# A change to a kernel

A Trainium2 kernel in Tile for eight cores. Each change is traced through the code before it is run; then its result is given, and at the end why.

## The inputs

From the reference program:

~~~python
D_MODEL = 1024
BATCH = 1
SEQ = 2048
DEPTH = 1
SB_HEAD_DIM = 64
SB_WIDTH = D_MODEL // 2
SB_HEADS = SB_WIDTH // SB_HEAD_DIM
GLA_HEADS = 4
GLA_WIDTH = D_MODEL - SB_WIDTH
GLA_DV = GLA_WIDTH // GLA_HEADS
GLA_DK = GLA_DV // 2
GLA_KEY_WIDTH = GLA_HEADS * GLA_DK
GLA_GATE_RANK = 16
GLA_GATE_NORMALIZER = 16.0
GLA_CHUNK = 64
Q_BLOCK = 128
D_FF = 2816
CONV_WIDTH = 3
EPS = 1e-6
IN_SPLITS = (SB_WIDTH, SB_WIDTH, SB_WIDTH,
             GLA_KEY_WIDTH, GLA_KEY_WIDTH, GLA_WIDTH,
             GLA_GATE_RANK, GLA_WIDTH)
IN_COLS = sum(IN_SPLITS)
kernel_name = "hybrid_stickbreak_gla_convffn"
_drawn_inputs = setup_float32
def setup_float32(seed: int = 0) -> dict:
    key = jax.random.key(0)
    ks = jax.random.split(key, 16)
    nrm = lambda k, shape, s: jax.random.normal(k, shape, dtype=jnp.float32) * s
    gain = lambda k, shape: 1.0 + 0.02 * jax.random.normal(k, shape, dtype=jnp.float32)
    return {
        "x": nrm(ks[0], (BATCH, SEQ, D_MODEL), 1.0),
        "attn_norm_g": gain(ks[1], (DEPTH, D_MODEL)),
        "w_in": nrm(ks[2], (DEPTH, D_MODEL, IN_COLS), D_MODEL ** -0.5),
        "w_gate_up": nrm(ks[3], (DEPTH, GLA_GATE_RANK, GLA_KEY_WIDTH), GLA_GATE_RANK ** -0.5),
        "b_gate_up": nrm(ks[4], (DEPTH, GLA_KEY_WIDTH), 0.1),
        "sb_out_g": gain(ks[5], (DEPTH, SB_WIDTH)),
        "gla_out_g": gain(ks[6], (DEPTH, GLA_WIDTH)),
        "w_out": nrm(ks[7], (DEPTH, D_MODEL, D_MODEL), D_MODEL ** -0.5),
        "ffn_norm_g": gain(ks[8], (DEPTH, D_MODEL)),
        "w_ffn_up": nrm(ks[9], (DEPTH, D_MODEL, 2 * D_FF), D_MODEL ** -0.5),
        "conv_w": nrm(ks[10], (DEPTH, CONV_WIDTH, 2 * D_FF), CONV_WIDTH ** -0.5),
        "conv_b": nrm(ks[11], (DEPTH, 2 * D_FF), 0.01),
        "w_ffn_down": nrm(ks[12], (DEPTH, D_FF, D_MODEL), D_FF ** -0.5),
        "final_norm_g": gain(ks[13], (D_MODEL,)),
    }
def setup_float32(seed=0):
    import zlib
    import numpy as np
    out = dict(_drawn_inputs(seed))
    spreads = {}
    factors = {'b_gate_up': 3.629,
     'sb_out_g': 4.625,
     'gla_out_g': 7.774,
     'ffn_norm_g': 4.874,
     'conv_b': 8.0,
     'final_norm_g': 2.743}
    for name, (base, spread) in spreads.items():
        noise = np.random.default_rng([zlib.crc32(name.encode()), seed]).standard_normal(out[name].shape)
        drawn = base * np.exp(spread * noise) if base else spread * noise
        out[name] = __import__('jax').numpy.asarray(drawn.astype(out[name].dtype))
    for name, factor in factors.items():
        out[name] = (out[name] * factor).astype(out[name].dtype)
    return out
def setup_inputs():
    return {k: jnp.asarray(v).astype(jnp.bfloat16) for k, v in setup_float32(0).items()}
~~~

## The kernel

This version passes the check below. Lines that stand in the diff are not repeated here, as marked.

~~~python
import numpy as np
import ml_dtypes
import concourse.bass as bass
from concourse import mybir
F32 = mybir.dt.float32
BF16 = mybir.dt.bfloat16
F16 = mybir.dt.float16
ALU = mybir.AluOpType
ACT = mybir.ActivationFunctionType
S = 2048
D = 1024
FF = 2816
NI = FF // 128
NA = 9
# ... lines 15 to 21 stand in the diff
    ident = np.eye(128, dtype=np.float32)
    u = np.arange(128)[:, None]
    s = np.arange(128)[None, :]
    strict = (u < s).astype(np.float32)
    gla = ((u <= s) & (u // 64 == s // 64)).astype(np.float32)
    lo = np.zeros((128, 128), np.float32)
    lo[:64, :] = 1.0
    ones = np.ones((128, 128), np.float32)
    gla4 = np.tile(gla, (1, 4))
    scan = np.tile((np.arange(512) % 64 != 0).astype(np.float32)[None, :], (128, 1))
# ... lines 32 to 41 stand in the diff
        nc.inline_tensor(ch, name="cst_h"),
        nc.inline_tensor(sel, name="cst_sel"),
    )
def kernel(tc, ins, outs):
    nc = tc.nc
    x = ins["x"]
    out = outs[0]
    pid = nc.partition_id()
    hh = pid // 2
    cb_d, ch_d, sel_d = _consts(nc)
    pers = tc.alloc_tile_pool(name="pers", bufs=1)
# ... lines 53 to 64 stand in the diff
    ones_b = cb[:, 384:512]
# ... lines 66 to 76 stand in the diff
    w_in = ins["w_in"]
# ... lines 78 to 140 stand in the diff
    lrT = p1.tile([16, 8, 128], BF16, name="lrT")
    nc.vector.tensor_copy(lrT[:], plr[:])
    pgw = psum([128, 8, 64], F32, "mm", 2)
# ... lines 144 to 170 stand in the diff
    def up_load(dst, i0, n, k, eng):
        return eng.dma_start(
            out=dst[:, k, :, :],
            in_=w_up[0, k * 128:(k + 1) * 128, :].rearrange("p (h c) -> p h c", h=2)[:, :, i0 * 128:(i0 + n) * 128],
        )
    gate_inst = None
    late = []
    stgA = p2.tile([88, 128], BF16, name="stgA")
    stgB = p2.tile([96, 128], BF16, name="stgB")
    nc.sync.dma_start(out=stgA[:], in_=ins["conv_w"][0, 0:2, :].rearrange("t (r p) -> (t r) p", p=128))
    nc.sync.dma_start(out=stgB[0:44, :], in_=ins["conv_w"][0, 2, :].rearrange("(r p) -> r p", p=128))
# ... lines 182 to 220 stand in the diff
        p = proj(256)
        xm = W.tile([128, 512], F32, name="xm", tag="xm", bufs=1)
        xr = W.tile([64, 512], F32, name="xr", tag="xr", bufs=1)
        nc.vector.tensor_scalar(xm[:], p[:], bgf[:], -40.0, ALU.add, ALU.max)
        nc.vector.tensor_scalar(xr[:], p[0:64, :], bgf[0:64, :], -40.0, ALU.add, ALU.min)
        ogs = W.tile([128, 512], BF16, name="ogs", tag="ogs", bufs=1)
        nc.vector.tensor_scalar(ogs[64:128, :], p[64:128, :], goutf[64:128, :], None, ALU.mult)
        nc.scalar.activation(xm[:], xm[:], ACT.Exp, scale=-1.0)
        nc.scalar.activation(xm[:], xm[:], ACT.Ln, bias=1.0)
        sig = W.tile([128, 512], BF16, name="sig", tag="sig", bufs=1)
        nc.scalar.activation(sig[64:128, :], xm[64:128, :], ACT.Exp, scale=-1.0)
        sog = W.tile([128, 512], BF16, name="sog", tag="sog", bufs=2)
        nc.vector.tensor_tensor(sog[64:128, :], ogs[64:128, :], sig[64:128, :], ALU.mult)
        nc.vector.scalar_tensor_tensor(xr[:], xr[:], 40.0, xm[0:64, :], ALU.add, ALU.subtract)
        bb = W.tile([64, 512], F32, name="bb", tag="bb", bufs=1)
        nc.vector.tensor_tensor_scan(bb[:], m_scan[0:64, :], xr[:], 0.0, ALU.mult, ALU.add)
        eb = W.tile([128, 512], F32, name="eb", tag="eb", bufs=1)
        nc.scalar.activation(eb[0:64, :], bb[:], ACT.Exp, scale=1.0 / 16)
        nc.scalar.activation(eb[64:128, :], bb[:], ACT.Exp, scale=-1.0 / 16)
        nc.vector.tensor_copy(dec[:, 8 * c:8 * c + 8], eb[0:64, 63:512:64])
        p = proj(128)
        nc.vector.scalar_tensor_tensor(qd[0:64, cs], p[0:64, :], 0.125, eb[0:64, :], ALU.mult, ALU.mult)
        nc.vector.tensor_tensor(kiT[0:64, cs], p[64:128, :], eb[64:128, :], ALU.mult)
# ... lines 244 to 266 stand in the diff
        pa = psum([128, 4, 128], F32, "g", 1)
        for t in range(4):
            b0 = c * 512 + t * 128
            nc.tensor.matmul(pa[:, t, :], kiT[:, b0:b0 + 128], qd[:, b0:b0 + 128], start=True, stop=True)
        am = W.tile([128, 4, 128], BF16, name="am", tag="am", bufs=1)
        nc.vector.tensor_tensor(am[:].rearrange("p a b -> p (a b)"), pa[:].rearrange("p a b -> p (a b)"), m_gla4, ALU.mult)
        po = psum([128, 512], F32, "g", 1)
        for t in range(4):
            nc.tensor.matmul(
                po[:, t * 128:(t + 1) * 128], vn[:, 4 * c + t, 64:192], am[:, t, :],
                start=(t == 0), stop=False, skip_group_check=True,
            )
            for a in range(2):
                n = 8 * c + 2 * t + a
                if n == 0:
                    continue
                q0 = t * 128 + a * 64
                nc.tensor.matmul(
                    po[:, q0:q0 + 64],
                    Pv[:, n, :, :].rearrange("p a b -> p (a b)"),
                    qd[:, c * 512 + q0:c * 512 + q0 + 64],
# ... lines 288 to 308 stand in the diff
                nc.vector.scalar_tensor_tensor(e[:, q0:q0 + 128], e[:, q0:q0 + 128], ECLAMP, m_strict, ALU.min, ALU.mult)
                if q0 + 128 < 512:
                    nc.vector.tensor_scalar(e[:, q0 + 128:], e[:, q0 + 128:], ECLAMP, None, ALU.min)
            else:
                nc.vector.tensor_scalar(e[:], e[:], ECLAMP, None, ALU.min)
            sp = W.tile([128, 512], F16, name="sp", tag="sp", bufs=3)
            nc.scalar.activation(sp[:, q0:], e[:, q0:], ACT.Ln, bias=1.0)
            L = psum([128, 512], F32, "L", 2)
            last = R is None
            nc.tensor.matmul(L[:, q0:], tri_h, sp[:, q0:], start=True, stop=last, skip_group_check=True)
            r0 = q0 + 128 if i >= 0 else 0
            if not last:
                nc.tensor.matmul(L[:, r0:], ones_h, R[:, r0:], start=False, stop=True, skip_group_check=True)
            if j > 0:
                Rn = W.tile([128, 512], F16, name="R", tag="R", bufs=3)
                if i >= 0:
                    nc.vector.tensor_copy(Rn[:, q0:q0 + 128], sp[:, q0:q0 + 128])
# ... lines 326 to 332 stand in the diff
            w = W.tile([128, 512], BF16, name="ww", tag="ww", bufs=3)
            nc.vector.tensor_tensor(w[:, q0:], e[:, q0:], g[:, q0:], ALU.mult)
            nc.tensor.matmul(
                pO[:, q0:], vn[:, j, 0:128], w[:, q0:], start=(j == 4 * c + 3), stop=(j == 0), skip_group_check=True
            )
        osq = W.tile([64, 512], BF16, name="osq", tag="osq", bufs=1)
        nc.scalar.activation(osq[:], pO[0:64, :], ACT.Square)
# ... lines 340 to 355 stand in the diff
            for k in range(8):
                late.append(up_load(wuA, 0, NA, k, nc.sync))
    for ld in late:
        tc.add_manual_dep(
# ... lines 360 to 394 stand in the diff
            out=wd[:, q * 11:(q + 1) * 11, :],
# ... lines 396 to 481 stand in the diff
    pers.release()
~~~

## The check

Each version is built for the chip and then run in the instruction-level simulator with its race detector on. The run must end, and the outputs must be finite and agree with the reference within bounds. A version can fail by a data race, a semaphore race, a deadlock, NaN or inf, wrong values, a read of memory that it has not written, or a refusal by the build. The simulator fills memory that was never written with NaN and refuses most reads of bytes that still belong to an earlier tile. Tile gives a tile its slot at its first write; tiles of one tag take their slots in the order in which the code first writes them, while other ready work may be reordered; a deadlock over slots is found when the kernel is built.

## Change 1, to the kernel above

~~~diff
--- before.py
+++ after.py
@@ -15,7 +15,8 @@
 EPS = 1e-6
 GROUPS = [list(range(8))]
 ECLAMP = 1e19
-TW = 258
+TW = 264
+NE = 6
 def input_shard_spec():
     return {}
 def _consts(nc):
@@ -32,10 +33,13 @@
     cb = np.concatenate([ident, strict, lo, ones, gla4, scan], 1).astype(ml_dtypes.bfloat16)
     tri = (u >= s).astype(np.float32)
     ch = np.concatenate([tri, ones], 1).astype(np.float16)
-    sel = np.zeros((8, 16, 2), np.float32)
-    for r in range(1, 8):
-        sel[r, 2 * r, 0] = 1.0
-        sel[r, 2 * r + 1, 1] = 1.0
+    sel = np.zeros((8, 22, 8), np.float32)
+    for r in range(8):
+        for j in range(2):
+            if r > 0:
+                sel[r, 2 * r + j, j] = 1.0
+            for c in range(1, 4):
+                sel[r, 14 + 2 * c + j, 2 * c + j] = 1.0
     sel = sel.astype(ml_dtypes.bfloat16)
     return (
         nc.inline_tensor(cb, name="cst_bf"),
@@ -53,12 +57,21 @@
     p2 = tc.alloc_tile_pool(name="p2", bufs=1)
     p1 = tc.alloc_tile_pool(name="p1", bufs=1, side="right")
     ps = tc.alloc_tile_pool(name="ps", bufs=1, space=bass.MemoryType.PSUM)
+    nc.scalar.preload_act_table_set("natural_log_exp_and_others")
+    cb = pers.tile([128, 1536], BF16, name="cb")
     xn = pers.tile([128, 2, D], BF16, name="xn")
-    for t in range(2):
-        eng = nc.sync if t == 0 else nc.scalar
-        eng.dma_start(out=xn[:, t, :], in_=x[0, bass.ds(pid * 256 + t * 128, 128), :])
-    cb = pers.tile([128, 1536], BF16, name="cb")
-    nc.sync.dma_start(out=cb[:], in_=cb_d[:, :])
+    def xload(c, eng):
+        eng.dma_start(
+            out=xn[(c % 2) * 64:(c % 2) * 64 + 64, c // 2, :],
+            in_=x[0, bass.ds(pid * 64 + c * 512, 64), :],
+        )
+    stg0 = p1.tile([8, 128], BF16, name="stg0")
+    xload(0, nc.sync)
+    xload(1, nc.scalar)
+    nc.sync.dma_start(out=cb[:, 0:128], in_=cb_d[:, 0:128])
+    nc.scalar.dma_start(out=stg0[:], in_=ins["attn_norm_g"][0, :].rearrange("(r p) -> r p", p=128))
+    xload(2, nc.sync)
+    xload(3, nc.scalar)
     ident = cb[:, 0:128]
     m_strict = cb[:, 128:256]
     ones_lo = cb[:, 256:384]
@@ -66,11 +79,8 @@
     m_gla4 = cb[:, 512:1024]
     m_scan = cb[:, 1024:1536]
     ch = pers.tile([128, 256], F16, name="ch")
-    nc.scalar.dma_start(out=ch[:], in_=ch_d[:, :])
     tri_h = ch[:, 0:128]
     ones_h = ch[:, 128:256]
-    stg0 = p1.tile([8, 128], BF16, name="stg0")
-    nc.sync.dma_start(out=stg0[:], in_=ins["attn_norm_g"][0, :].rearrange("(r p) -> r p", p=128))
     w1 = p1.tile([128, 8, 512], BF16, name="w1")
     wlr = p1.tile([128, 8, 16], BF16, name="wlr")
     wg = p1.tile([16, 64], BF16, name="wg")
@@ -78,63 +88,74 @@
     def wcol(dst, off, n, eng):
         eng.dma_start(out=dst, in_=w_in[0, :, bass.ds(off, n)].rearrange("(k p) c -> p k c", p=128))
     wcol(w1[:, :, 0:64], pid * 64, 64, nc.sync)
-    wcol(w1[:, :, 64:128], pid * 64 + 512, 64, nc.scalar)
+    wcol(w1[:, :, 64:128], pid * 64 + 512, 64, nc.sync)
+    wcol(w1[:, :, 384:448], pid * 64 + 1024, 64, nc.sync)
+    wcol(w1[:, :, 448:512], pid * 64 + 2048, 64, nc.sync)
     nc.sync.dma_start(out=wlr[:], in_=w_in[0, :, 2560:2576].rearrange("(k p) c -> p k c", p=128))
-    nc.scalar.dma_start(out=wg[:], in_=ins["w_gate_up"][0, :, bass.ds(hh * 64, 64)])
-    wcol(w1[:, :, 384:448], pid * 64 + 1024, 64, nc.sync)
-    wcol(w1[:, :, 128:192], hh * 64 + 1536, 64, nc.scalar)
+    nc.sync.dma_start(out=wg[:], in_=ins["w_gate_up"][0, :, bass.ds(hh * 64, 64)])
+    wcol(w1[:, :, 320:384], pid * 64 + 2576, 64, nc.sync)
+    wcol(w1[:, :, 128:192], hh * 64 + 1536, 64, nc.sync)
     wcol(w1[:, :, 192:256], hh * 64 + 1792, 64, nc.sync)
-    wcol(w1[:, :, 320:384], pid * 64 + 2576, 64, nc.scalar)
-    wcol(w1[:, :, 448:512], pid * 64 + 2048, 64, nc.sync)
+    nc.sync.dma_start(out=ch[:], in_=ch_d[:, :])
+    nc.sync.dma_start(out=cb[:, 128:1536], in_=cb_d[:, 128:1536])
     bgb = pers.tile([128, 1], BF16, name="bgb")
-    nc.vector.memset(bgb[:], 0.0)
+    gout = pers.tile([128, 1], BF16, name="gout")
     nc.sync.dma_start(out=bgb[0:64, :], in_=ins["b_gate_up"][0, bass.ds(hh * 64, 64)].rearrange("(p o) -> p o", o=1))
-    gout = pers.tile([128, 1], BF16, name="gout")
-    nc.scalar.dma_start(out=gout[0:64, :], in_=ins["sb_out_g"][0, bass.ds(pid * 64, 64)].rearrange("(p o) -> p o", o=1))
-    nc.scalar.dma_start(out=gout[64:128, :], in_=ins["gla_out_g"][0, bass.ds(pid * 64, 64)].rearrange("(p o) -> p o", o=1))
-    bgf = pers.tile([128, 1], F32, name="bgf")
-    nc.vector.tensor_copy(bgf[:], bgb[:])
-    goutf = pers.tile([128, 1], F32, name="goutf")
-    nc.vector.tensor_copy(goutf[:], gout[:])
-    nc.scalar.preload_act_table_set("natural_log_exp_and_others")
+    nc.sync.dma_start(out=gout[0:64, :], in_=ins["sb_out_g"][0, bass.ds(pid * 64, 64)].rearrange("(p o) -> p o", o=1))
+    nc.sync.dma_start(out=gout[64:128, :], in_=ins["gla_out_g"][0, bass.ds(pid * 64, 64)].rearrange("(p o) -> p o", o=1))
+    epst = pers.tile([128, 1], F32, name="epst")
+    nc.vector.memset(epst[:], EPS)
     def psum(shape, dt, tag, bufs):
         return ps.tile(shape, dt, name=tag, tag=tag, bufs=bufs)
+    hT = p1.tile([128, 4, 8, 64, 8], BF16, name="hT")
+    hown = p1.tile([128, 4, 64, 8], BF16, name="hown")
     g1 = p1.tile([128, 8], F32, name="g1")
-    pt = psum([128, 8], BF16, "mm", 2)
-    nc.tensor.transpose(pt[:], stg0[:], ident[0:8, 0:8])
-    nc.vector.tensor_copy(g1[:], pt[:])
-    hT = p1.tile([128, 8, 8, 256], BF16, name="hT")
-    hown = p1.tile([128, 8, 256], BF16, name="hown")
     for t in range(2):
         sq = p1.tile([128, D], BF16, name="sqx", tag="sqx", bufs=1)
         ssq = p1.tile([128, 1], F32, name="ssqx", tag="ssqx", bufs=2)
-        if t == 0:
+        if t == 1:
             nc.vector.scalar_tensor_tensor(sq[:], xn[:, t, :], 1.0, xn[:, t, :], ALU.mult, ALU.mult, accum_out=ssq[:])
         else:
             nc.scalar.activation(sq[:], xn[:, t, :], ACT.Square, accum_out=ssq[:])
         rs = p1.tile([128, 1], F32, name="rsx", tag="rsx", bufs=2)
-        epsb = p1.tile([128, 1], F32, name="epsb", tag="epsb", bufs=2)
-        nc.vector.tensor_scalar(epsb[:], ssq[:], 1.0 / D, EPS, ALU.mult, ALU.add)
-        nc.scalar.activation(rs[:], epsb[:], ACT.Ln)
+        nc.scalar.activation(rs[:], ssq[:], ACT.Ln, scale=1.0 / D, bias=epst[:])
         nc.scalar.activation(rs[:], rs[:], ACT.Exp, scale=-0.5)
+        if t == 0:
+            pt = psum([128, 8], BF16, "mm", 2)
+            nc.tensor.transpose(pt[:], stg0[:], ident[0:8, 0:8])
+            nc.vector.tensor_copy(g1[:], pt[:])
         xs = p1.tile([128, D], BF16, name="xs", tag="xs", bufs=2)
         nc.vector.tensor_scalar(xs[:], xn[:, t, :], rs[:], None, ALU.mult)
         pT = psum([128, 8, 128], BF16, "z", 2)
         for k in range(8):
             nc.tensor.transpose(pT[:, k, :], xs[:, k * 128:(k + 1) * 128], ident)
-        nc.vector.tensor_tensor(
-            hown[:, :, t * 128:(t + 1) * 128], pT[:], g1[:].unsqueeze(2).to_broadcast([128, 8, 128]), ALU.mult
-        )
-    def bcast(dst, src, **kw):
-        with tc.collective(replica_groups=GROUPS, shared_outs=[dst], sems=1) as cc:
-            (recv,) = cc.sems
-            inc = cc.remote_dma_broadcast_einops(dst, src, remote_sem=recv, **kw)
-            cc.wait_inc(recv, inc, acquire=[dst])
+        for c2 in range(2):
+            nc.vector.tensor_tensor(
+                hown[:, 2 * t + c2, :, :].rearrange("p t k -> p k t"),
+                pT[:, :, c2 * 64:c2 * 64 + 64],
+                g1[:].unsqueeze(2).to_broadcast([128, 8, 64]),
+                ALU.mult,
+            )
+    def bcast(pairs, **kw):
+        with tc.collective(replica_groups=GROUPS, shared_outs=[d for d, _ in pairs], sems=len(pairs)) as cc:
+            incs = [
+                cc.remote_dma_broadcast_einops(d, sr, remote_sem=sm, **kw)
+                for (d, sr), sm in zip(pairs, cc.sems)
+            ]
+            for (d, _), sm, inc in zip(pairs, cc.sems, incs):
+                cc.wait_inc(sm, inc, acquire=[d])
     bcast(
-        hT[:].rearrange("p r k t -> p r (k t)"),
-        hown[:].rearrange("p k t -> p (k t)"),
+        [
+            (hT[:, c].rearrange("p r t k -> p r (t k)"), hown[:, c].rearrange("p t k -> p (t k)"))
+            for c in range(4)
+        ],
         repeat="R p f -> S p R f",
     )
+    bgf = pers.tile([128, 1], F32, name="bgf")
+    nc.vector.tensor_copy(bgf[0:64, :], bgb[0:64, :])
+    nc.vector.memset(bgf[64:128, :], 0.0)
+    goutf = pers.tile([128, 1], F32, name="goutf")
+    nc.vector.tensor_copy(goutf[:], gout[:])
     plr = psum([16, 8, 128], BF16, "mm", 2)
     for k in range(8):
         nc.tensor.transpose(plr[:, k, :], wlr[:, k, :], ident)
@@ -144,27 +165,23 @@
     for k in range(8):
         nc.tensor.matmul(pgw[:, k, :], lrT[:, k, :], wg[:], start=True, stop=True)
     nc.vector.tensor_copy(w1[:, :, 256:320], pgw[:])
-    qT = p2.tile([128, S], BF16, name="qT")
+    qd = p2.tile([64, S], BF16, name="qd")
+    kiT = p2.tile([64, S], BF16, name="kiT")
+    kn = p2.tile([128, 16, 64], BF16, name="kn")
+    Pv = p2.tile([64, 32, 2, 64], BF16, name="Pv")
+    dec = p2.tile([64, 32], F32, name="dec")
+    qk = p2.tile([128, S], BF16, name="qk")
     kT = p2.tile([128, S], BF16, name="kT")
-    qd = p2.tile([128, S], BF16, name="qd")
-    kiT = p2.tile([128, S], BF16, name="kiT")
     vn = p2.tile([128, 16, 192], BF16, name="vn")
-    kn2 = p2.tile([128, 16, 2, 64], BF16, name="kn2")
-    Tall = p2.tile([64, 32, 64], F32, name="Tall")
-    Pv = p2.tile([128, 32, 2, 64], BF16, name="Pv")
-    dec = p2.tile([64, 32], F32, name="dec")
-    snd_g = p2.tile([128, 8, TW], BF16, name="snd_g")
-    snd_s = p2.tile([64, 8, TW], BF16, name="snd_s")
-    for tl in (qT, kT, qd, kiT):
-        nc.gpsimd.memset(tl[64:128, :], 0.0)
-    nc.gpsimd.memset(kn2[64:128, :, 0, :], 0.0)
-    nc.gpsimd.memset(kn2[0:64, :, 1, :], 0.0)
-    nc.gpsimd.memset(Pv[64:128, :, :, :], 0.0)
-    nc.gpsimd.memset(Pv[0:64, 0, :, :], 0.0)
-    nc.vector.memset(snd_g[:, 0, 0:2], 0.0)
-    nc.vector.memset(snd_s[:, 0, 0:2], 0.0)
+    snd_s = p2.tile([64, 4, 8, 66], BF16, name="snd_s")
+    nc.gpsimd.memset(kT[64:128, :], 0.0)
+    nc.gpsimd.memset(Pv[:, 0, :, :], 0.0)
     rcv_g = pers.tile([128, 8, TW], BF16, name="rcv_g")
     oT = pers.tile([128, 8, TW], BF16, name="oT")
+    snd_g = pers.tile([128, 8, 4, 66], BF16, name="snd_g")
+    x1 = pers.tile([128, 8, TW], BF16, name="x1")
+    nc.vector.memset(snd_g[:, 0, 0, 0:2], 0.0)
+    nc.vector.memset(snd_s[:, 0, 0, 0:2], 0.0)
     wo = pers.tile([128, 8, D], BF16, name="wo")
     wuA = pers.tile([128, 8, 2, NA * 128], BF16, name="wuA")
     w_up = ins["w_ffn_up"]
@@ -182,39 +199,99 @@
     nc.sync.dma_start(out=stgB[44:88, :], in_=ins["conv_b"][0, :].rearrange("(r p) -> r p", p=128))
     nc.sync.dma_start(out=stgB[88:96, :], in_=ins["ffn_norm_g"][0, :].rearrange("(r p) -> r p", p=128))
     cw = pers.tile([128, 184], F32, name="cw")
-    xh = pers.tile([16, D], BF16, name="xh")
+    xh = pers.tile([22, D], BF16, name="xh")
     nc.vector.memset(xh[0:2, :], 0.0)
-    nc.sync.dma_start(
-        out=xh[2:16, :],
-        in_=x[0, 254:2046, :].rearrange("(r q) d -> r q d", q=256)[:, 0:2, :],
-    )
-    sel = pers.tile([16, 2], BF16, name="sel")
-    nc.sync.dma_start(out=sel[:], in_=sel_d[bass.ds(pid, 1), :, :].rearrange("o a b -> (o a) b"))
+    for r in range(1, 8):
+        nc.scalar.dma_start(out=xh[2 * r:2 * r + 2, :], in_=x[0, r * 64 - 2:r * 64, :])
+    for c in range(1, 4):
+        nc.scalar.dma_start(out=xh[14 + 2 * c:16 + 2 * c, :], in_=x[0, bass.ds(pid * 64 + (c * 512 - 2), 2), :])
+    sel = pers.tile([22, 8], BF16, name="sel")
+    nc.scalar.dma_start(out=sel[:], in_=sel_d[bass.ds(pid, 1), :, :].rearrange("o a b -> (o a) b"))
     W = p2
     prevT = None
+    def exchange(chunks, with_gla):
+        pairs = [(oT[0:64, :, c * 66:(c + 1) * 66], snd_s[:, c]) for c in chunks]
+        if with_gla:
+            pairs.append((rcv_g[:], snd_g[:].rearrange("p s c t -> p s (c t)")))
+        bcast(pairs, rearrange="R p S f -> S p R f")
+    x1g = snd_g[:].rearrange("p s c t -> p s (c t)")
+    x1q = rcv_g
+    rfb = pers.tile([128, TW], BF16, name="rfb")
+    def gla_norm():
+        for h in range(4):
+            pg = psum([128, 512], F32, "g", 1)
+            for a in range(2):
+                nc.tensor.matmul(pg[:, 0:TW], ones_lo, rcv_g[:, 2 * h + a, :], start=(a == 0), stop=(a == 1))
+            rg = pers.tile([128, TW], F32, name="rg", tag="rg", bufs=1)
+            nc.scalar.activation(rg[64:128, :], pg[64:128, 0:TW], ACT.Ln, scale=1.0 / 128, bias=epst[64:128, :])
+            nc.scalar.activation(rg[64:128, :], rg[64:128, :], ACT.Exp, scale=-0.5)
+            for a in range(2):
+                nc.vector.tensor_tensor(oT[64:128, 2 * h + a, :], rcv_g[64:128, 2 * h + a, :], rg[64:128, :], ALU.mult)
+    def w_out(c0, n, mg, act, tags):
+        nt = n * 66
+        cols = slice(c0 * 66, c0 * 66 + nt)
+        for gi, m0 in enumerate(range(0, 8, mg)):
+            p = psum([128, 512], F32, tags[gi % len(tags)], 2)
+            for mi in range(mg):
+                ms = slice((m0 + mi) * 128, (m0 + mi + 1) * 128)
+                b0 = mi * nt
+                pv = p[:, b0:b0 + nt].rearrange("p (c t) -> p c t", t=66)
+                nc.tensor.matmul(
+                    pv[:, :, 0:2], xh[:, ms], sel[:, 2 * c0:2 * (c0 + n)].rearrange("p (c j) -> p c j", j=2),
+                    start=(mi == 0), stop=False, skip_group_check=True,
+                )
+                c = c0
+                while c < c0 + n:
+                    w = 2 if (c % 2 == 0 and c + 1 < c0 + n) else 1
+                    o0 = (c % 2) * 64
+                    nc.tensor.matmul(
+                        pv[:, c - c0:c - c0 + w, 2:66], xn[:, c // 2, ms], ident[:, o0:o0 + w * 64],
+                        start=False, stop=False, skip_group_check=True,
+                    )
+                    c += w
+                for r in range(8):
+                    nc.tensor.matmul(
+                        p[:, b0:b0 + nt], wo[:, r, ms], oT[:, r, cols], start=False, stop=(r == 7), skip_group_check=True
+                    )
+            pp = p[:, 0:mg * nt].rearrange("p (m t) -> p m t", m=mg)
+            nc.vector.tensor_copy(x1[:, m0:m0 + mg, cols], pp)
+            if act:
+                nc.scalar.activation(x1q[:, m0:m0 + mg, cols], pp, ACT.Square)
+                eng = nc.vector
+            else:
+                eng = nc.gpsimd
+                eng.tensor_tensor(x1q[:, m0:m0 + mg, cols], x1[:, m0:m0 + mg, cols], x1[:, m0:m0 + mg, cols], ALU.mult)
+            eng.tensor_tensor(
+                x1g[:, m0:m0 + mg, cols], x1[:, m0:m0 + mg, cols],
+                cw[:, 176 + m0:176 + m0 + mg].unsqueeze(2).to_broadcast([128, mg, nt]), ALU.mult,
+            )
+        p = psum([128, 512], F32, "g", 1)
+        for m in range(8):
+            nc.tensor.matmul(p[:, 0:nt], ones_b, x1q[:, m, cols], start=(m == 0), stop=(m == 7))
+        rf = pers.tile([128, TW], F32, name="rg", tag="rg", bufs=1)
+        nc.scalar.activation(rf[:, 0:nt], p[:, 0:nt], ACT.Ln, scale=1.0 / D, bias=epst[:])
+        nc.scalar.activation(rfb[:, cols], rf[:, 0:nt], ACT.Exp, scale=-0.5)
+        nc.vector.tensor_tensor(
+            x1g[:, :, cols], x1g[:, :, cols], rfb[:, cols].unsqueeze(1).to_broadcast([128, 8, nt]), ALU.mult
+        )
     for c in range(4):
         cs = slice(c * 512, (c + 1) * 512)
-        def rhs(k):
-            return hT[:, 2 * c:2 * c + 2, k, :]
+        hc = hT[:, c].rearrange("p r t k -> p (r t) k")
         def proj(col):
             p = psum([128, 512], F32, "mm", 2)
             for k in range(8):
-                nc.tensor.matmul(p[:], w1[:, k, col:col + 128], rhs(k), start=(k == 0), stop=(k == 7))
+                nc.tensor.matmul(p[:], w1[:, k, col:col + 128], hc[:, :, k], start=(k == 0), stop=(k == 7))
             return p
         p = proj(0)
-        i0 = nc.vector.tensor_copy(qT[0:64, cs], p[0:64, :])
-        if c == 0:
+        i0 = nc.vector.tensor_copy(qk[:, cs], p[:])
+        if c == 2:
             gate_inst = i0
         nc.vector.tensor_copy(kT[0:64, cs], p[64:128, :])
         p = psum([128, 4, 128], F32, "mm", 2)
         for t in range(4):
             for k in range(8):
                 nc.tensor.matmul(
-                    p[:, t, :],
-                    hT[:, 2 * c + t // 2, k, (t % 2) * 128:(t % 2) * 128 + 128],
-                    w1[:, k, 384:512],
-                    start=(k == 0),
-                    stop=(k == 7),
+                    p[:, t, :], hc[:, t * 128:(t + 1) * 128, k], w1[:, k, 384:512], start=(k == 0), stop=(k == 7)
                 )
         nc.vector.tensor_copy(vn[:, 4 * c:4 * c + 4, 0:128], p[:])
         nc.gpsimd.tensor_copy(vn[:, 4 * c:4 * c + 4, 128:192], vn[:, 4 * c:4 * c + 4, 64:128])
@@ -244,23 +321,28 @@
         pk = psum([128, 4, 64], BF16, "g", 1)
         for t in range(4):
             nc.tensor.transpose(pk[:, t, :], kiT[0:64, c * 512 + t * 128:c * 512 + (t + 1) * 128], ident[0:64, 0:64])
-        nc.vector.tensor_copy(kn2[0:64, 4 * c:4 * c + 4, 0, :], pk[0:64])
-        nc.vector.tensor_copy(kn2[64:128, 4 * c:4 * c + 4, 1, :], pk[64:128])
+        nc.vector.tensor_copy(kn[:, 4 * c:4 * c + 4, :], pk[:])
         pkv = psum([64, 8, 64], F32, "g", 1)
         for t in range(4):
             for a in range(2):
-                nc.tensor.matmul(pkv[:, 2 * t + a, :], kn2[:, 4 * c + t, a, :], vn[:, 4 * c + t, 64:128], start=True, stop=True)
+                hs = slice(64 * a, 64 * a + 64)
+                nc.tensor.matmul(
+                    pkv[:, 2 * t + a, :], kn[hs, 4 * c + t, :], vn[hs, 4 * c + t, 64:128], start=True, stop=True
+                )
+        Tc = W.tile([64, 8, 64], F32, name="Tc", tag="Tc", bufs=2)
         for n in range(8):
             g = 8 * c + n
             if g == 0:
-                nc.vector.tensor_copy(Tall[:, 0, :], pkv[:, 0, :])
+                nc.vector.tensor_copy(Tc[:, 0, :], pkv[:, 0, :])
             else:
-                nc.vector.scalar_tensor_tensor(Tall[:, g, :], Tall[:, g - 1, :], dec[:, g - 1:g], pkv[:, n, :], ALU.mult, ALU.add)
+                prv = Tc[:, n - 1, :] if n else prevT[:, 7, :]
+                nc.vector.scalar_tensor_tensor(Tc[:, n, :], prv, dec[:, g - 1:g], pkv[:, n, :], ALU.mult, ALU.add)
+        prevT = Tc
         n0 = 8 * c
         n1 = min(8 * c + 8, 31)
         nc.gpsimd.tensor_tensor(
-            Pv[0:64, n0 + 1:n1 + 1, :, :],
-            Tall[:, n0:n1, :].unsqueeze(2).to_broadcast([64, n1 - n0, 2, 64]),
+            Pv[:, n0 + 1:n1 + 1, :, :],
+            Tc[:, 0:n1 - n0, :].unsqueeze(2).to_broadcast([64, n1 - n0, 2, 64]),
             dec[:, n0:n1].unsqueeze(2).unsqueeze(3).to_broadcast([64, n1 - n0, 2, 64]),
             ALU.mult,
         )
@@ -288,21 +370,32 @@
                     start=False, stop=True, skip_group_check=True,
                 )
         nc.scalar.activation(
-            snd_g[0:64, 2 * c:2 * c + 2, 2:TW], po[0:64, :].rearrange("p (a b) -> p a b", a=2), ACT.Square
+            snd_g[0:64, :, c, 2:66], po[0:64, :].rearrange("p (a b) -> p a b", a=8), ACT.Square
         )
         nc.vector.tensor_tensor(
-            snd_g[64:128, 2 * c:2 * c + 2, 2:TW],
-            po[64:128, :].rearrange("p (a b) -> p a b", a=2),
-            sog[64:128, :].rearrange("p (a b) -> p a b", a=2),
+            snd_g[64:128, :, c, 2:66],
+            po[64:128, :].rearrange("p (a b) -> p a b", a=8),
+            sog[64:128, :].rearrange("p (a b) -> p a b", a=8),
             ALU.mult,
         )
+        nc.gpsimd.tensor_copy(snd_g[:, 1:8, c, 0:2], snd_g[:, 0:7, c, 64:66])
+        if c:
+            nc.gpsimd.tensor_copy(snd_g[:, 0, c, 0:2], snd_g[:, 7, c - 1, 64:66])
+        if c == 3:
+            exchange(range(3), True)
+        if c == 3:
+            p1.release()
+            p3 = tc.alloc_tile_pool(name="p3", bufs=1, side="right")
+            wuB = p3.tile([128, 8, 2, (NI - NA) * 128], BF16, name="wuB")
+            for k in range(8):
+                up_load(wuB, NA, NI - NA, k, nc.sync)
         pO = psum([128, 512], F32, "O", 1)
         R = None
         for j in range(4 * c + 3, -1, -1):
             i = j - 4 * c
             q0 = max(0, 128 * i)
             z = psum([128, 512], F32, "z", 2)
-            nc.tensor.matmul(z[:, q0:], kT[:, j * 128:(j + 1) * 128], qT[:, c * 512 + q0:(c + 1) * 512], start=True, stop=True)
+            nc.tensor.matmul(z[:, q0:], kT[:, j * 128:(j + 1) * 128], qk[:, c * 512 + q0:(c + 1) * 512], start=True, stop=True)
             e = W.tile([128, 512], BF16, name="e", tag="e", bufs=3)
             nc.scalar.activation(e[:, q0:], z[:, q0:], ACT.Exp, scale=0.125)
             if i >= 0:
@@ -326,7 +419,7 @@
                     if r0 < 512:
                         nc.vector.tensor_tensor(Rn[:, r0:], R[:, r0:], sp[:, r0:], ALU.add)
                 else:
-                    nc.vector.tensor_tensor(Rn[:], R[:], sp[:], ALU.add)
+                    nc.gpsimd.tensor_tensor(Rn[:], R[:], sp[:], ALU.add)
                 R = Rn
             g = W.tile([128, 512], BF16, name="gg", tag="gg", bufs=2)
             nc.scalar.activation(g[:, q0:], L[:, q0:], ACT.Exp, scale=-1.0)
@@ -340,16 +433,18 @@
         pss = psum([128, 512], F32, "g", 1)
         nc.tensor.matmul(pss[:], ones_lo[0:64, :], osq[:], start=True, stop=True)
         rso = W.tile([64, 512], F32, name="rso", tag="rso", bufs=1)
-        nc.vector.tensor_scalar(rso[:], pss[0:64, :], 1.0 / 64, EPS, ALU.mult, ALU.add)
-        nc.scalar.activation(rso[:], rso[:], ACT.Ln)
+        nc.scalar.activation(rso[:], pss[0:64, :], ACT.Ln, scale=1.0 / 64, bias=epst[0:64, :])
         nc.scalar.activation(rso[:], rso[:], ACT.Exp, scale=-0.5)
         nc.vector.scalar_tensor_tensor(
-            snd_s[:, 2 * c:2 * c + 2, 2:TW],
-            pO[0:64, :].rearrange("p (a b) -> p a b", a=2),
+            snd_s[:, c, :, 2:66],
+            pO[0:64, :].rearrange("p (a b) -> p a b", a=8),
             goutf[0:64, :],
-            rso[:].rearrange("p (a b) -> p a b", a=2),
+            rso[:].rearrange("p (a b) -> p a b", a=8),
             ALU.mult, ALU.mult,
         )
+        nc.vector.tensor_copy(snd_s[:, c, 1:8, 0:2], snd_s[:, c, 0:7, 64:66])
+        if c:
+            nc.vector.tensor_copy(snd_s[:, c, 0, 0:2], snd_s[:, c - 1, 7, 64:66])
         if c == 0:
             late.append(nc.sync.dma_start(out=wo[0:64, :, :], in_=ins["w_out"][0, 0:512, :].rearrange("(s p) d -> p s d", p=64)))
             late.append(nc.sync.dma_start(out=wo[64:128, :, :], in_=ins["w_out"][0, 512:1024, :].rearrange("(s p) d -> p s d", p=64)))
@@ -360,35 +455,61 @@
             ld.ins, gate_inst.ins.name,
             mybir.DependencyInfo(mybir.DependencyClass.Sync, mybir.DependencyReason.DATA), reason="late weights",
         )
-    nc.vector.tensor_copy(snd_g[:, 1:8, 0:2], snd_g[:, 0:7, 256:258])
-    bcast(rcv_g[:], snd_g[:], rearrange="R p S f -> S p R f")
-    for h in range(4):
-        pg = psum([128, 512], F32, "g", 1)
-        for a in range(2):
-            nc.tensor.matmul(pg[:, 0:TW], ones_lo, rcv_g[:, 2 * h + a, :], start=(a == 0), stop=(a == 1))
-        rg = W.tile([128, TW], F32, name="rg", tag="rg", bufs=2)
-        nc.vector.tensor_scalar(rg[64:128, :], pg[64:128, 0:TW], 1.0 / 128, EPS, ALU.mult, ALU.add)
-        nc.scalar.activation(rg[64:128, :], rg[64:128, :], ACT.Ln)
-        nc.scalar.activation(rg[64:128, :], rg[64:128, :], ACT.Exp, scale=-0.5)
-        for a in range(2):
-            nc.vector.tensor_tensor(oT[64:128, 2 * h + a, :], rcv_g[64:128, 2 * h + a, :], rg[64:128, :], ALU.mult)
     pw = psum([128, 96], BF16, "g", 1)
     nc.tensor.transpose(pw[:, 0:88], stgA[:], ident[0:88, 0:88])
     nc.vector.tensor_copy(cw[:, 0:88], pw[:, 0:88])
     pw = psum([128, 96], BF16, "g", 1)
     nc.tensor.transpose(pw[:], stgB[:], ident[0:96, 0:96])
     nc.vector.tensor_copy(cw[:, 88:184], pw[:])
-    nc.vector.tensor_copy(snd_s[:, 1:8, 0:2], snd_s[:, 0:7, 256:258])
-    bcast(oT[0:64, :, :], snd_s[:], rearrange="R p S f -> S p R f")
-    p1.release()
-    p3 = tc.alloc_tile_pool(name="p3", bufs=1, side="right")
-    wuB = p3.tile([128, 8, 2, (NI - NA) * 128], BF16, name="wuB")
-    for k in range(8):
-        up_load(wuB, NA, NI - NA, k, nc.sync)
+    gla_norm()
+    w_out(0, 3, 2, False, ["mm"])
+    exchange([3], False)
     p2.release()
     p4 = tc.alloc_tile_pool(name="p4", bufs=1)
-    ps.release()
-    ps = tc.alloc_tile_pool(name="ps2", bufs=1, space=bass.MemoryType.PSUM)
+    actT = p4.tile([128, NI, 256], BF16, name="actT")
+    def ffn_up(i, c0, n, tags):
+        nt = n * 66
+        cols = slice(c0 * 66, c0 * 66 + nt)
+        wt, ii = (wuA, i) if i < NA else (wuB, i - NA)
+        res = []
+        for hx in range(2):
+            f = hx * NI + i
+            p = psum([128, 512], F32, tags[(2 * i + hx) % len(tags)], 2)
+            for k in range(8):
+                nc.tensor.matmul(
+                    p[:, 0:nt], wt[:, k, hx, ii * 128:(ii + 1) * 128], x1g[:, k, cols], start=(k == 0), stop=(k == 7)
+                )
+            pv = p[:, 0:nt].rearrange("p (c t) -> p c t", t=66)
+            cv = p4.tile([128, 4, 64], F32, name="cv", tag="cv", bufs=3)
+            nc.scalar.activation(
+                cv[:, 0:n, :], pv[:, :, 2:66], ACT.Identity, bias=cw[:, 132 + f:133 + f], scale=cw[:, 88 + f:89 + f]
+            )
+            nc.vector.scalar_tensor_tensor(
+                cv[:, 0:n, :], pv[:, :, 1:65], cw[:, 44 + f:45 + f], cv[:, 0:n, :], ALU.mult, ALU.add
+            )
+            if hx == 0:
+                c2 = p4.tile([128, 4, 64], F32, name="c2", tag="c2", bufs=3)
+            else:
+                c2 = p4.tile([128, 4, 64], BF16, name="c3", tag="c3", bufs=3)
+            nc.vector.scalar_tensor_tensor(
+                c2[:, 0:n, :], pv[:, :, 0:64], cw[:, f:f + 1], cv[:, 0:n, :], ALU.mult, ALU.add
+            )
+            res.append(c2)
+        sl = p4.tile([128, 4, 64], BF16, name="sl", tag="sl", bufs=3)
+        nc.scalar.activation(sl[:, 0:n, :], res[0][:, 0:n, :], ACT.Silu)
+        nc.vector.tensor_tensor(
+            actT[:, i, c0 * 64:(c0 + n) * 64].rearrange("p (c t) -> p c t", t=64), sl[:, 0:n, :], res[1][:, 0:n, :], ALU.mult
+        )
+    with tc.high_priority():
+        w_out(3, 1, 4, True, ["z"])
+    for i in range(NE):
+        ffn_up(i, 0, 3, ["mm"])
+    x1c = p4.tile([128, 8, 256], BF16, name="x1c")
+    for m in range(8):
+        nc.gpsimd.tensor_copy(
+            x1c[:, m, :].rearrange("p (c t) -> p c t", t=64),
+            x1[:, m, :].rearrange("p (c t) -> p c t", t=66)[:, :, 2:66],
+        )
     wd = p4.tile([128, NI, D], BF16, name="wd")
     for q in range(2):
         nc.sync.dma_start(
@@ -396,86 +517,51 @@
             in_=ins["w_ffn_down"][0, q * 1408:(q + 1) * 1408, :].rearrange("(i p) d -> p i d", p=128),
         )
     gfin = p4.tile([128, D], BF16, name="gfin")
-    nc.scalar.dma_start(out=gfin[:], in_=ins["final_norm_g"][:].unsqueeze(0).to_broadcast([128, D]))
-    x1 = p4.tile([128, 8, TW], BF16, name="x1")
-    x1g = p4.tile([128, 8, TW], BF16, name="x1g")
-    x1q = rcv_g
-    for m in range(8):
-        ms = slice(m * 128, (m + 1) * 128)
-        p = psum([128, 512], F32, "up", 4)
-        nc.tensor.matmul(p[:, 0:2], xh[:, ms], sel[:], start=True, stop=False, skip_group_check=True)
-        for t in range(2):
-            nc.tensor.matmul(p[:, 2 + t * 128:130 + t * 128], xn[:, t, ms], ident, start=False, stop=False, skip_group_check=True)
-        for r in range(8):
-            nc.tensor.matmul(p[:, 0:TW], wo[:, r, ms], oT[:, r, :], start=False, stop=(r == 7), skip_group_check=True)
-        nc.vector.tensor_copy(x1[:, m, :], p[:, 0:TW])
-        nc.scalar.activation(x1q[:, m, :], p[:, 0:TW], ACT.Square)
-        nc.vector.tensor_scalar(x1g[:, m, :], x1[:, m, :], cw[:, 176 + m:177 + m], None, ALU.mult)
-    p = psum([128, 512], F32, "up", 4)
-    for m in range(8):
-        nc.tensor.matmul(p[:, 0:TW], ones_b, x1q[:, m, :], start=(m == 0), stop=(m == 7))
-    rf = p4.tile([128, TW], F32, name="rf")
-    nc.vector.tensor_scalar(rf[:], p[:, 0:TW], 1.0 / D, EPS, ALU.mult, ALU.add)
-    nc.scalar.activation(rf[:], rf[:], ACT.Ln)
-    rfb = p4.tile([128, TW], BF16, name="rfb")
-    nc.scalar.activation(rfb[:], rf[:], ACT.Exp, scale=-0.5)
-    h2 = x1g
-    for m in range(8):
-        nc.vector.tensor_tensor(h2[:, m, :], x1g[:, m, :], rfb[:], ALU.mult)
-    actT = p4.tile([128, NI, 256], BF16, name="actT")
-    for i in range(NI):
-        wt, ii = (wuA, i) if i < NA else (wuB, i - NA)
-        res = []
-        for hx in range(2):
-            f = hx * NI + i
-            p = psum([128, 512], F32, "up", 4)
-            for k in range(8):
-                nc.tensor.matmul(p[:, 0:TW], wt[:, k, hx, ii * 128:(ii + 1) * 128], h2[:, k, :], start=(k == 0), stop=(k == 7))
-            cv = p4.tile([128, 256], F32, name="cv", tag="cv", bufs=3)
-            nc.scalar.activation(cv[:], p[:, 2:TW], ACT.Identity, bias=cw[:, 132 + f:133 + f], scale=cw[:, 88 + f:89 + f])
-            nc.vector.scalar_tensor_tensor(cv[:], p[:, 1:TW - 1], cw[:, 44 + f:45 + f], cv[:], ALU.mult, ALU.add)
-            if hx == 0:
-                c2 = p4.tile([128, 256], F32, name="c2", tag="c2", bufs=3)
-            else:
-                c2 = p4.tile([128, 256], BF16, name="c3", tag="c3", bufs=3)
-            nc.vector.scalar_tensor_tensor(c2[:], p[:, 0:TW - 2], cw[:, f:f + 1], cv[:], ALU.mult, ALU.add)
-            res.append(c2)
-        sl = p4.tile([128, 256], BF16, name="sl", tag="sl", bufs=3)
-        nc.scalar.activation(sl[:], res[0][:], ACT.Silu)
-        nc.vector.tensor_tensor(actT[:, i, :], sl[:], res[1][:], ALU.mult)
+    nc.sync.dma_start(out=gfin[:], in_=ins["final_norm_g"][:].unsqueeze(0).to_broadcast([128, D]))
+    for i in range(NE):
+        ffn_up(i, 3, 1, ["mm", "z", "L"])
+    for i in range(NE, NI):
+        ffn_up(i, 0, 4, ["mm", "z", "L"])
     p3.release()
     p5 = tc.alloc_tile_pool(name="p5", bufs=1, side="right")
     yb = p4.tile([128, 2, D], BF16, name="yb")
     nhalf = p4.tile([128, 1], F32, name="nhalf")
     nc.vector.memset(nhalf[:], -0.5)
     for t in range(2):
-        p = psum([128, D], F32, "dn", 2)
+        sqj = p4.tile([128, 512], BF16, name="sqj", tag="sqj", bufs=1)
+        s2 = p4.tile([128, 2], F32, name="s2", tag="s2", bufs=2)
+        pp = []
         for n2 in range(2):
+            p = psum([128, 512], F32, "z" if n2 == 0 else "L", 2)
+            pp.append(p)
             for m in range(4):
-                mm = 4 * n2 + m
-                nc.tensor.matmul(
-                    p[:, mm * 128:(mm + 1) * 128], x1[:, mm, 2 + t * 128:130 + t * 128], ident,
+                nc.tensor.matmul(
+                    p[:, m * 128:(m + 1) * 128],
+                    x1c[:, 4 * n2 + m, t * 128:(t + 1) * 128],
+                    ident,
                     start=(m == 0), stop=False, skip_group_check=True,
                 )
             for i in range(NI):
                 nc.tensor.matmul(
-                    p[:, n2 * 512:(n2 + 1) * 512], actT[:, i, t * 128:(t + 1) * 128], wd[:, i, n2 * 512:(n2 + 1) * 512],
+                    p[:], actT[:, i, t * 128:(t + 1) * 128], wd[:, i, n2 * 512:(n2 + 1) * 512],
                     start=False, stop=(i == NI - 1), skip_group_check=True,
                 )
-        sqj = p4.tile([128, D], BF16, name="sqj", tag="sqj", bufs=1)
-        s2 = p4.tile([128, 2], F32, name="s2", tag="s2", bufs=2)
-        nc.scalar.activation(sqj[:, 0:512], p[:, 0:512], ACT.Square, accum_out=s2[:, 0:1])
-        nc.scalar.activation(sqj[:, 512:], p[:, 512:], ACT.Square, accum_out=s2[:, 1:2])
+            nc.scalar.activation(sqj[:], p[:], ACT.Square, accum_out=s2[:, n2:n2 + 1])
         rr = p4.tile([128, 1], F32, name="rr", tag="rr", bufs=2)
         nc.vector.tensor_tensor(rr[:], s2[:, 0:1], s2[:, 1:2], ALU.add)
         nc.vector.tensor_scalar(rr[:], rr[:], 1.0 / D, EPS, ALU.mult, ALU.add)
         nc.gpsimd.tensor_tensor(rr[:], rr[:], nhalf[:], ALU.pow)
-        nc.vector.scalar_tensor_tensor(yb[:, t, :], p[:], rr[:], gfin[:], ALU.mult, ALU.mult)
+        for n2 in range(2):
+            nc.vector.scalar_tensor_tensor(
+                yb[:, t, n2 * 512:(n2 + 1) * 512], pp[n2][:], rr[:], gfin[:, n2 * 512:(n2 + 1) * 512], ALU.mult, ALU.mult
+            )
         every = p5.tile([128, 8, D], BF16, name="every", tag="every", bufs=2)
-        bcast(every[:], yb[:, t, :], repeat="R p f -> S p R f")
-        nc.sync.dma_start(
-            out=out[0, :, :].rearrange("(r q p) d -> q p r d", q=2, p=128)[t], in_=every[:]
-        )
+        bcast([(every[:], yb[:, t, :])], repeat="R p f -> S p R f")
+        for c2 in range(2):
+            (nc.sync if c2 == 0 else nc.scalar).dma_start(
+                out=out[0, :, :].rearrange("(c r t) d -> c t r d", r=8, t=64)[2 * t + c2],
+                in_=every[c2 * 64:(c2 + 1) * 64, :, :],
+            )
     ps.release()
     p4.release()
     p5.release()
~~~

### Trace

1. Hunks in order.
   - Constants: TW 258→264, NE added, sel becomes (8,22,8).
   - Loads: x arrives as four 64-token chunks; `cb` is split; DMAs change queue.
   - Norm: `epst` added; hT and hown re-laid as chunk, core, token, k; `bcast` takes pairs with one semaphore each.
   - Buffers: qT becomes qk; qd, kiT, Pv have 64 partitions; kn2 becomes kn; Tall becomes Tc; snd_g, x1 move to pers; several memsets go.
   - New helpers: exchange, gla_norm, w_out. Loop: gate at c==2, pkv from kn halves, exchange and p1 release at c==3, one R add on gpsimd.
   - Tail: PSUM pool kept; FFN split into 3+1 chunks for i<6; output in z and L; new out layout.

2. Token ownership. Chunk c of core pid is `x[0, bass.ds(pid * 64 + c * 512, 64), :]` at partition (c%2)*64, slot c//2. For t=1, c2=1, `hown[:, 2 * t + c2, :, :]` takes pT columns 64:128, which is chunk 3. `hT[:, c]` then flattens (r t) to token c*512+r*64+t, which is what proj and the vn matmul index. Final rows: `"(c r t) d -> c t r d"` at [2t+c2] takes every[c2*64:...], the same order.

3. Halo. For r=7, c=0, rows 14 and 15 of xh hold x[446:448] and sel puts them in columns 0 and 1. For c=3, rows 20 and 21 hold x[pid*64+1534] onward and sel columns 6 and 7 pick them. Core 0, c=0 has zero columns, and rows 0 and 1 are set by `nc.vector.memset(xh[0:2, :], 0.0)`. All 22 rows are written before use.

4. Does any read meet bytes without a writer? qk rows 64:128 hold k values, finite, and meet zeros in kT[64:128] from the gpsimd memset. bgf[64:128] is memset. snd_g and snd_s columns 0:2 come from the neighbouring segment's 64:66, with [.,0,0,0:2] set to zero; for c=2 the source is segment 7 of c=1, written one trip earlier. ident uses only cb[:,0:128], loaded first, and the remainder has its own DMA. Pv[:,0] is memset. Every byte here has a named writer.

5. SBUF space. pers: cb 3072, xn 4096, ch 512, five small 160, rcv_g, oT, snd_g, x1 16896, wo 16384, wuA 36864, cw 736, xh 2048, sel 32, rfb 544, rg 1056: 82400 bytes. p2: fixed 37632 plus work 34816 = 72448. p1 about 54048: total 208896. With p3's 53248: 208096. With p4 in full (wd 45056, actT 11264, x1c 4096, yb 4096, cv and c2 6144, c3 and sl 3072, gfin 2048, sqj 1024, small 160 = 76960): 212608 against about 212,800, and yb and sqj are first written after `p3.release()`. It fits, narrowly.

6. PSUM banks: mm 2, z 2, g 1, L 2, O 1 make 8; w_out needs 396 or 264 columns, ffn_up at most 264, and each output tile 512. None exceeds a bank.

7. w_out accumulation. `start=(mi == 0)` clears the whole bank for four quadrants, so mi=1's first writes overwrite and later ones add, as the Trainium skill's PSUM page states for groups on disjoint columns. For n=3: c=0 has w=2, c=2 has w=1 with o0=0. For c0=3, o0=64 picks partitions 64:128. The sums are right.

8. Aliases. x1g is snd_g and x1q is rcv_g. rcv_g is acquired, read in gla_norm, then overwritten in w_out; snd_g is overwritten after its send in program order, and Tile tracks the source read. oT columns 198:264 arrive by a second exchange while w_out(0,3) reads 0:198. Disjoint, and each pair has its own semaphore.

9. Does the gate at c==2 make a cycle? The wo and wuA loads are written at c==0 and now depend on the qk copy of c==2. That copy needs proj, w1 and hT only, none of which needs wo or wuA; the printed loop has no other sync DMA before c==3. No cycle appears, though an edge to a later instruction is unusual.

10. The pkv matmuls. Formerly `kn2[:, 4 * c + t, a, :]` used all 128 partitions with a zeroed half. Now `hs = slice(64 * a, 64 * a + 64)` and both operands are `kn[hs, ...]`, `vn[hs, ...]`. For c=0, t=0: a=0 reads partitions 0:64, row tile 0; a=1 reads 64:128, row tile 64. Outputs are pkv[:,0,:] and pkv[:,1,:]: same 64 partitions, same 2 KiB bank, adjacent 64 columns. The order alternates 0, 64, 0, 64 for eight matmuls in every c.

11. Does anything order the two row tiles? TensorE queue order is all that stands between them; no wait, no other engine, no different PSUM tile. The tensor engine page says matmuls in distinct row groups run concurrently, starting about 4 ns apart. The PSUM page says two TensorE writes from different row tiles of one tiling mode into one bank × quadrant raise a collision at four or more columns; here there are 64. Tile's bank tracking does not cover two TensorE instructions. The removed zero padding was what kept every such matmul on the full array. So pkv 0 and 1 conflict already at c=0.

12. Other short-K matmuls, transposes apart: pgw (K=16), pa (K=64), Pv (K=64) and pss (K=64) all start at partition 0, and the K=22 halo matmul starts at 0, followed by K=128 matmuls that use those same rows. No second distinct row tile shares a bank there.

13. FFN: conv taps at 0:64, 1:65, 2:66 per 66-wide chunk match the two-token halo; actT columns 0:192 and 192:256 are both filled for i<6. The gpsimd operands are all SBUF.

14. Weighing. The first and most definite fault is the alternation of row tiles 0 and 64 into the pkv bank, met on every core in the first chunk. The c==2 gate edge and the thin SBUF margin are weaker doubts. The forecast is a PSUM bank conflict between unordered TensorE writes; the remaining chance is that the check does not model row-tile concurrency.

Verdict before the run: it fails with a data race (chance of passing: 36 in 100).

### Result

The version failed with a data race.

~~~text
concourse.bass_interp.WorkerRaceCondition: Worker process crashed during simulation: 1 (exit code 1), 2 (exit code 1), 3 (exit code 1), 4 (exit code 1), 5 (exit code 1), 6 (exit code 1), 7 (exit code 1), 8 (exit code 1)
Worker 1 raised bass_rust.PsumBankConflict: PSUM bank conflict (core 0): PE WRITE(g_358) and the earlier PE WRITE(g_358) both use PSUM bank 4, partitions 0-31, and nothing orders them: the earlier instruction is PE instruction #228 and engine PE is only synchronized with PE instructions through #214. PSUM collision: two Tensor Engine matmuls from different row tiles (stationary operands at SBUF partitions 0 and 64, tiling mode 64x64) write the same PSUM bank quadrant (partitions 0-63 and 0-63) without ordering. The PE array runs different row tiles of one tiling mode concurrently; on trn2 this [cut]
Prior Instruction I-359 :  PE Matmult out=[dt.float32@g_358_set:[[512, 64], [1, 64]]] in=[dt.bfloat16@vn_233_set+64:[[3072, 64], [1, 64]], dt.bfloat16@kn_228_set:[[1024, 64], [1, 64]]] start_tensor_calc=True stop_tensor_calc=True tile_size=(64, 64) tile_position=(0, 0) ldweights=False  layer=timed_kernel
Current Instruction I-360 :  PE Matmult out=[dt.float32@g_358_set+64:[[512, 64], [1, 64]]] in=[dt.bfloat16@vn_233_set+196672:[[3072, 64], [1, 64]], dt.bfloat16@kn_228_set+65536:[[1024, 64], [1, 64]]] start_tensor_calc=True stop_tensor_calc=True tile_size=(64, 64) tile_position=(64, 0) ldweights=False  layer=timed_kernel
Prior Instruction Traceback:
File "kernel.py", line 329, in kernel
nc.tensor.matmul(
Current Instruction Traceback:
File "kernel.py", line 329, in kernel
nc.tensor.matmul(
(The other workers'
~~~

## Trying a fix

Steps 10 and 11 found it: I-359 (row tile 0, `kn` partitions 0:64) and I-360 (row tile 64) both write `g_358`, bank 4, unordered past PE #214. The repair must give each row tile its own bank; the unpadded `kn` can stay.

~~~diff
--- before.py
+++ after.py
@@ -323,10 +323,10 @@
             nc.tensor.transpose(pk[:, t, :], kiT[0:64, c * 512 + t * 128:c * 512 + (t + 1) * 128], ident[0:64, 0:64])
         nc.vector.tensor_copy(kn[:, 4 * c:4 * c + 4, :], pk[:])
-        pkv = psum([64, 8, 64], F32, "g", 1)
+        pkv = [psum([64, 4, 64], F32, "g", 1), psum([64, 4, 64], F32, "mm", 2)]
         for t in range(4):
             for a in range(2):
                 hs = slice(64 * a, 64 * a + 64)
                 nc.tensor.matmul(
-                    pkv[:, 2 * t + a, :], kn[hs, 4 * c + t, :], vn[hs, 4 * c + t, 64:128], start=True, stop=True
+                    pkv[a][:, t, :], kn[hs, 4 * c + t, :], vn[hs, 4 * c + t, 64:128], start=True, stop=True
                 )
         Tc = W.tile([64, 8, 64], F32, name="Tc", tag="Tc", bufs=2)
@@ -334,8 +334,8 @@
             g = 8 * c + n
             if g == 0:
-                nc.vector.tensor_copy(Tc[:, 0, :], pkv[:, 0, :])
+                nc.vector.tensor_copy(Tc[:, 0, :], pkv[0][:, 0, :])
             else:
                 prv = Tc[:, n - 1, :] if n else prevT[:, 7, :]
-                nc.vector.scalar_tensor_tensor(Tc[:, n, :], prv, dec[:, g - 1:g], pkv[:, n, :], ALU.mult, ALU.add)
+                nc.vector.scalar_tensor_tensor(Tc[:, n, :], prv, dec[:, g - 1:g], pkv[n % 2][:, n // 2, :], ALU.mult, ALU.add)
         prevT = Tc
         n0 = 8 * c
~~~

Row tile 0 now writes only the `g` tile and row tile 64 only the `mm` tile, two live tiles and so two banks. Chunk n = 2t + a is read back as `pkv[n % 2][:, n // 2, :]`. The count stays at eight banks. The next `proj` may wait for the `Tc` reads, which need nothing later, so no slot cycle appears. The exchanges, the aliases and the tail are the main risk. Chance of passing: 72 in 100.

The patched version passed the check.

The run confirms that the patched version passes; it was not run on a chip. The patch cures the fault: the two row tiles now write separate banks, and the unpadded `kn` stays. It gives up one `mm` slot while the `Tc` reads last, so the next chunk's `proj` tiles have less room to run ahead. A bank for each row tile is not the only repair, although the text before the patch says it must be: the zeroed halves of `kn2` also kept the rule.

## Why change 1 failed

The deciding rule is in the message and in the Trainium skill's PSUM page: different row tiles of one tiling mode run concurrently and may not write one bank quadrant unordered. Before the change the zeroed halves of `kn2` made every matmul of this loop one full-height row tile. A run on the chip would be exposed to the fault: the page reports error 1004 for such writes at four or more fp32 columns. This kernel on a chip: not run.

The trace in hindsight. The forecast was right, by the right cause. Steps 10 and 11 decided it, and both hold. A recount gives the same numbers: step 5's 208896, 208096 and 212608 against about 212,800, step 6's eight banks, and step 3's rows 14, 15, 20 and 21. The patched version still needs eight banks, because its second tile takes an existing `mm` slot.

Step 8 rested on how Tile tracks a broadcast's source read, which no printed line shows. Step 14 named no second fault, only doubts. The failing version reached simulation, so its build found no slot deadlock and no lack of space; step 9's edge to the c==2 copy and step 5's thin margin are settled. The patched version keeps that edge and passes.

To carry over. When a change makes matmuls read their operands from different partition ranges, as the slices 0:64 and 64:128 do here once the zero padding is gone, check whether the resulting row tiles write the same PSUM bank and quadrant with nothing but TensorE queue order between them.
